# A change to a kernel

A Trainium2 kernel in Tile for eight cores. Each change is traced through the code before it is run; then its result is given, and at the end why.

## The inputs

From the reference program:

~~~python
D_MODEL = 1024
BATCH = 1
SEQ = 256
DEPTH = 1
MOBA_HEADS = 8
MOBA_HEAD_DIM = 128
MOBA_WIDTH = MOBA_HEADS * MOBA_HEAD_DIM
MOBA_BLOCK = 256
MOBA_TOPK = 3
MOBA_QUERY_CHUNK = 64
DN_HEADS = 8
DN_KEY_DIM = 128
DN_VALUE_DIM = 128
DN_QK = DN_HEADS * DN_KEY_DIM
DN_V = DN_HEADS * DN_VALUE_DIM
DN_CONV = 4
DN_CHUNK = 64
IN_SIZES = (MOBA_WIDTH, MOBA_WIDTH, MOBA_WIDTH, DN_QK, DN_QK, DN_V, DN_V, DN_HEADS, DN_HEADS, D_MODEL, D_MODEL)
IN_WIDTH = sum(IN_SIZES)
N_EXPERTS = 64
N_GROUPS = 8
TOPK_GROUPS = 4
TOP_K = 8
EXPERT_DIM = 256
SHARED_DIM = 256
ROUTED_SCALE = 2.5
DISPATCH_BLOCK = 128
LN_EPS = 1e-5
RMS_EPS = 1e-6
L2_EPS = 1e-6
DEEPNORM_ALPHA = (2 * DEPTH) ** 0.25
DEEPNORM_BETA = (8 * DEPTH) ** -0.25
kernel_name = "moba_gdn_gated_merge_moe_deepnorm"
_drawn_inputs = setup_float32
def setup_float32(seed: int = 0) -> dict:
    key = jax.random.key(0)
    ks = jax.random.split(key, 24)
    def nrm(k, shape, scale):
        return jax.random.normal(k, shape, jnp.float32) * scale
    dt = jnp.exp(jax.random.uniform(ks[4], (DEPTH, DN_HEADS), jnp.float32, math.log(1e-3), math.log(1e-1)))
    return {
        "x": nrm(ks[0], (BATCH, SEQ, D_MODEL), 1.0),
        "w_in": nrm(ks[1], (DEPTH, D_MODEL, IN_WIDTH), D_MODEL ** -0.5),
        "dn_conv_w": nrm(ks[2], (DEPTH, DN_CONV, 2 * DN_QK + DN_V), DN_CONV ** -0.5),
        "dn_a_log": jnp.log(jax.random.uniform(ks[3], (DEPTH, DN_HEADS), jnp.float32, 1.0, 16.0)),
        "dn_dt_bias": jnp.log(jnp.expm1(dt)),
        "dn_norm_w": 1.0 + nrm(ks[5], (DEPTH, DN_VALUE_DIM), 0.02),
        "w_branch_a": nrm(ks[6], (DEPTH, MOBA_WIDTH, D_MODEL), MOBA_WIDTH ** -0.5),
        "w_branch_b": nrm(ks[7], (DEPTH, DN_V, D_MODEL), DN_V ** -0.5),
        "w_out": nrm(ks[8], (DEPTH, D_MODEL, D_MODEL), D_MODEL ** -0.5 * DEEPNORM_BETA),
        "ln1_g": 1.0 + nrm(ks[9], (DEPTH, D_MODEL), 0.02),
        "ln1_b": nrm(ks[10], (DEPTH, D_MODEL), 0.02),
        "w_router": nrm(ks[11], (DEPTH, D_MODEL, N_EXPERTS), D_MODEL ** -0.5),
        "router_bias": nrm(ks[12], (DEPTH, N_EXPERTS), 0.01),
        "w_gate_e": nrm(ks[13], (DEPTH, N_EXPERTS, D_MODEL, EXPERT_DIM), D_MODEL ** -0.5),
        "w_up_e": nrm(ks[14], (DEPTH, N_EXPERTS, D_MODEL, EXPERT_DIM), D_MODEL ** -0.5),
        "w_down_e": nrm(ks[15], (DEPTH, N_EXPERTS, EXPERT_DIM, D_MODEL), EXPERT_DIM ** -0.5 * DEEPNORM_BETA),
        "w_gate_s": nrm(ks[16], (DEPTH, D_MODEL, SHARED_DIM), D_MODEL ** -0.5),
        "w_up_s": nrm(ks[17], (DEPTH, D_MODEL, SHARED_DIM), D_MODEL ** -0.5),
        "w_down_s": nrm(ks[18], (DEPTH, SHARED_DIM, D_MODEL), SHARED_DIM ** -0.5 * DEEPNORM_BETA),
        "ln2_g": 1.0 + nrm(ks[19], (DEPTH, D_MODEL), 0.02),
        "ln2_b": nrm(ks[20], (DEPTH, D_MODEL), 0.02),
    }
def setup_float32(seed=0):
    import zlib
    import numpy as np
    out = dict(_drawn_inputs(seed))
    spreads = {}
    factors = {'dn_norm_w': 2.895, 'ln2_g': 2.837, 'ln2_b': 2.949}
    for name, (base, spread) in spreads.items():
        noise = np.random.default_rng([zlib.crc32(name.encode()), seed]).standard_normal(out[name].shape)
        drawn = base * np.exp(spread * noise) if base else spread * noise
        out[name] = __import__('jax').numpy.asarray(drawn.astype(out[name].dtype))
    for name, factor in factors.items():
        out[name] = (out[name] * factor).astype(out[name].dtype)
    return out
def setup_inputs():
    return {k: jnp.asarray(v).astype(jnp.bfloat16) for k, v in setup_float32(0).items()}
~~~

## The kernel

This version passes the check below. Parts that the changes do not touch are left out, as marked.

~~~python
from concourse import bass, mybir
dt = mybir.dt
BF = dt.bfloat16
F32 = dt.float32
AF = mybir.ActivationFunctionType
OP = mybir.AluOpType
AX = mybir.AxisListType
G8 = [list(range(8))]
ALPHA = 2.0 ** 0.25
S8 = ("core_a", "core_b", "hbm")
CAP = 56
SL = 64
MORE = 256 - CAP
DEPTH_Q = 6
DEPTH_S = 8
def input_shard_spec():
    return {
        "w_gate_e": (None, S8, None, None),
        "w_up_e": (None, S8, None, None),
        "w_down_e": (None, S8, None, None),
        "dn_a_log": (None, S8),
        "dn_dt_bias": (None, S8),
# ... lines 23 to 29 left out
def kernel(tc, ins, outs):
    nc = tc.nc
    V, A, T, P, SP = nc.vector, nc.scalar, nc.tensor, nc.gpsimd, nc.sync
    pid = SP.partition_id()
    pid_v = V.partition_id()
    SYNC = mybir.DependencyInfo(mybir.DependencyClass.Sync, mybir.DependencyReason.DATA)
    NOSYNC = mybir.DependencyInfo(mybir.DependencyClass.NoSync, mybir.DependencyReason.DATA)
    def after(b, a, info=NOSYNC):
        tc.add_manual_dep(b.ins, a.ins.name, info, reason="order")
    with tc.sbuf_pool(name="sb", bufs=1) as sb, tc.psum_pool(name="ps", bufs=1) as psp:
        def st(shape, dtype, name, **kw):
            return sb.tile(shape, dtype, name=name, **kw)
        NB = {"dn": 4, "at": 2, "g": 2}
        def ps(tag, shape, dtype=F32):
            return psp.tile(shape, dtype, name="ps_" + tag, tag=tag, bufs=NB[tag])
        chain = [None]
        def order(i):
            if chain[0] is not None:
                if chain[0] != "first":
                    after(i, chain[0])
                chain[0] = i
            return i
        def mm(o, l, r, start=True, stop=True):
            return order(T.matmul(o, lhsT=l, rhs=r, start=start, stop=stop))
        def tp(o, i, n=None):
            idn = ident if i.dtype == BF else identf
            return order(T.transpose(out=o, in_=i, identity=idn[:] if n is None else idn[0:n, 0:n]))
        hist = []
        def load(o, i, throttle=0):
            d = SP.dma_start(out=o, in_=i)
            if throttle:
                after(d, hist[-throttle], SYNC)
                after(d, hist[-1])
            hist.append(d)
            return d
# ... lines 65 to 68 left out
        COL = {"qa": 0, "ka": 1024, "va": 2048, "qb": 3072, "kb": 4096, "vb": 5120, "zb": 6144, "ga": 7184, "gb": 8208}
        W = {}
# ... lines 71 to 78 left out
        def loadw(n):
            load(W[n], w_in[:, bass.ds(pid * 128 + COL[n], 128)].rearrange("(k p) c -> p k c", p=128))
# ... lines 81 to 84 left out
        A.dma_start(out=wab[:], in_=w_in[:, 7168:7184].rearrange("(k p) c -> p k c", p=128))
        alg = st([128, 2], BF, "alg")
        A.dma_start(out=alg[:, 0:1], in_=ins["dn_a_log"][0:1, :].to_broadcast([128, 1]))
        A.dma_start(out=alg[:, 1:2], in_=ins["dn_dt_bias"][0:1, :].to_broadcast([128, 1]))
# ... lines 89 to 91 left out
        gbq = st([128, 4, 256], BF, "gbq")
        def loadgb(i, n):
            SP.dma_start(out=gb4[:, i], in_=ins[n][0].rearrange("(j n) -> j n", n=256))
# ... lines 95 to 108 left out
        def loadbr(n):
            load(wbr[n][:], ins["w_branch_" + n][0].rearrange("(p t) c -> p t c", t=8), DEPTH_S)
# ... lines 111 to 130 left out
        ident = st([128, 128], BF, "ident")
        P.memset(ident[:], 1.0)
        P.affine_select(out=ident[:], in_=ident[:], pattern=[[-1, 128]], compare_op=OP.is_equal, fill=0.0, base=0, channel_multiplier=1)
# ... lines 134 to 140 left out
        P.affine_select(out=triub[:], in_=onesb[:], pattern=[[1, 128]], compare_op=OP.is_ge, fill=0.0, base=0, channel_multiplier=-1)
        NEG = -1.0e6
        mk_ji = st([128, 128], BF, "mk_ji")
        P.affine_select(out=mk_ji[:], in_=zerob[:], pattern=[[1, 128]], compare_op=OP.is_ge, fill=NEG, base=0, channel_multiplier=-1)
        half = st([128, 32], F32, "half")
        V.memset(half[:], 0.5)
        nhalf = st([128, 32], F32, "nhalf")
        V.memset(nhalf[:], -0.5)
        LV = [1, 2, 4, 8, 16, 32, 64]
# ... lines 150 to 163 left out
        P.affine_select(out=mk_qk[:], in_=zerob[:], pattern=[[-1, 128]], compare_op=OP.is_ge, fill=NEG, base=0, channel_multiplier=1)
        selj = st([4, 128], BF, "selj")
        P.affine_select(out=selj[:], in_=onesb[0:4], pattern=[[1, 128]], compare_op=OP.is_ge, fill=0.0, base=0, channel_multiplier=-32)
        P.affine_select(out=selj[:], in_=selj[:], pattern=[[-1, 128]], compare_op=OP.is_ge, fill=0.0, base=31, channel_multiplier=32)
        cp = [V.tensor_copy, A.copy]
        TS = [slice(0, 128), slice(128, 256)]
# ... lines 170 to 172 left out
        def xT(k, sl=slice(0, 256)):
            return xT2[k // 4][:, k % 4, sl]
# ... lines 175 to 190 left out
        V.tensor_copy(out=vec[:], in_=pv[:])
        diag = [st([128, 4, 128], BF, "diag%d" % s) for s in range(3)]
        def mkdiag(s, eng):
            return [eng.tensor_scalar(out=diag[s][:, j], in0=ident[:], scalar1=vec[:, 4 * s + j:4 * s + j + 1], scalar2=None, op0=OP.mult) for j in range(4)]
        def projT(n, tag="g"):
            p = ps(tag, [128, 256])
            for k in range(8):
                mm(p[:], W[n][:, k], xT(k), k == 0, k == 7)
            return p
        def projtm(n, tag):
            p = ps(tag, [128, 2, 128])
            for t in range(2):
                for k in range(8):
                    mm(p[:, t], xT(k, TS[t]), W[n][:, k], k == 0, k == 7)
            return p
        algf = st([128, 2], F32, "algf")
        after(V.tensor_copy(out=algf[:], in_=alg[:]), i_xt[0])
        sx = st([128, 2, 2], F32, "sx")
        V.tensor_scalar_add(out=sx[:, 0], in0=pab[:, :, bass.ds(pid_v, 1)].rearrange("p t o -> p (t o)"), scalar1=algf[:, 1:2])
        V.tensor_scalar_mul(out=sx[:, 1], in0=pab[:, :, bass.ds(pid_v + 8, 1)].rearrange("p t o -> p (t o)"), scalar1=-1.0)
# ... lines 211 to 221 left out
        A.activation(out=sn[:], in_=sn[:], func=AF.Exp)
# ... lines 223 to 227 left out
        V.tensor_copy(out=cb[1][:, 3:], in_=pk[:])
        V.scalar_tensor_tensor(out=sx[:], in0=sx[:], scalar=0.0, in1=sn[:], op0=OP.max, op1=OP.add)
        gneg = st([128, 2], F32, "gneg")
        V.tensor_scalar(out=gneg[:], in0=sx[:, 0], scalar1=ea[:], scalar2=-1.0, op0=OP.mult, op1=OP.mult)
        ghl = [st([128, 2], BF, "ghl%d" % i) for i in range(2)]
        V.tensor_copy(out=ghl[0][:], in_=gneg[:])
        i_g = V.tensor_tensor(out=ghl[1][:], in0=gneg[:], in1=ghl[0][:], op=OP.subtract)
        def silu2(dst, p, th):
            i = A.activation(out=th[:], in_=p, func=AF.Tanh, scale=0.5)
            after(i, tl1)
            return V.scalar_tensor_tensor(out=dst, in0=th[:], scalar=1.0, in1=p, op0=OP.add, op1=OP.mult)
        def conv_cm(s, tag):
            p = ps(tag, [128, 256])
            for j in range(4):
                mm(p[:], diag[s][:, j], cb[s][:, j:j + 256], j == 0, j == 3)
            return p
# ... lines 244 to 252 left out
        V.tensor_copy(out=gc[:], in_=pgc[:])
        ngc = st([128, 2], F32, "ngc")
        V.tensor_scalar_mul(out=ngc[:], in0=gc[:, 0], scalar1=-1.0)
# ... lines 256 to 273 left out
        EX = [st([128, 128], F32, "EX%d" % t) for t in range(2)]
# ... lines 275 to 279 left out
        V.tensor_scalar_mul(out=ex[:, 0:2], in0=sx[:, 1], scalar1=-1.0)
        V.tensor_copy(out=ex[:, 2:3], in_=gc[:, 0, 1:2])
        V.tensor_tensor(out=ex[:, 3:4], in0=gc[:, 1, 0:1], in1=gc[:, 0, 0:1], op=OP.subtract)
# ... lines 283 to 289 left out
        V.tensor_scalar_add(out=nk[:], in0=pss[:], scalar1=4e-6)
        rb = st([128, 2], F32, "rb")
        V.reciprocal(out=rb[:], in_=nk[:])
        nrb = st([128, 2], F32, "nrb")
        V.scalar_tensor_tensor(out=nrb[:], in0=rb[:], scalar=-1.0, in1=ex[:, 0:2], op0=OP.mult, op1=OP.mult)
        NLT = st([128, 2, 128], BF, "NLT")
        for t in range(2):
            V.scalar_tensor_tensor(out=NLT[:, t], in0=pkk[t][:], scalar=nrb[:, t:t + 1], in1=EX[t][:], op0=OP.mult, op1=OP.mult)
        NL = {}
# ... lines 299 to 305 left out
        TT = [TT1[:, t] for t in range(2)]
        Tn = [None, None]
        X = [None, None]
        V.tensor_tensor(out=rb[:], in0=rb[:], in1=ex[:, 0:2], op=OP.mult)
        snk = st([128, 2], F32, "snk")
        P.tensor_tensor(out=snk[:], in0=nk[:], in1=half[:, 0:2], op=OP.pow)
# ... lines 312 to 314 left out
        A.copy(out=ktok[:], in_=pt[:])
        p = projT("vb", "at")
        A.copy(out=cb[2][:, 3:], in_=p[:])
# ... lines 318 to 321 left out
        RV = [RV0[:], RV1[:].rearrange("p a b -> p (a b)")]
# ... lines 323 to 330 left out
        def f_cq():
            pq = conv_cm(0, "g")
            silu2(qT[:], pq[:], st([128, 256], F32, "thq", tag="th", bufs=2))
            yield
        def f_q():
# ... lines 336 to 351 left out
            EQ = st([128, 128], F32, "EQ")
# ... lines 353 to 369 left out
        def f_n64():
            pn_ = ps("g", [128, 1])
            mm(pn_[:], normw[:], onesb[0:1, 0:1])
            A.activation(out=nwc[:], in_=pn_[:], func=AF.Copy, scale=0.5)
            for t in range(2):
                p = ps("g", [128, 128], BF)
                tp(p[:], NL[64][:, t])
                n = st([128, 128], BF, "N64_%d" % t)
                cp[t](out=n[:], in_=p[:])
                N64.append(n)
            yield
        def f_proj(n, fin):
            p = ps("at", [128, 256])
            for k in range(8):
                mm(p[:], W[n][:, k], xT(k), k == 0, k == 7)
                if k in (2, 5):
                    yield
            fin(p)
            yield
        def f_qa():
            return f_proj("qa", lambda p: A.activation(out=qaT[:], in_=p[:], func=AF.Copy, scale=128 ** -0.5))
        def f_ka():
            return f_proj("ka", lambda p: V.tensor_copy(out=kaT[:], in_=p[:]))
        def f_va():
            p = ps("g", [128, 2, 128])
            for t in range(2):
                for k in range(8):
                    mm(p[:, t], xT(k, TS[t]), W["va"][:, k], k == 0, k == 7)
                if t == 0:
                    yield
            A.copy(out=va[:], in_=p[:])
            yield
# ... lines 402 to 414 left out
        PT = st([128, 3, 128], BF, "PT")
        def f_pt(t):
            PTp = ps("at", [128, 2, 128], BF)
            for k in range(t + 1):
                tp(PTp[:, k], pn[t][:, k * 128:(k + 1) * 128])
            return V.tensor_copy(out=PT[:, t:2 * t + 1], in_=PTp[:, 0:t + 1])
        yaT = st([128, 256], BF, "yaT")
        def f_ya():
            pya = ps("at", [128, 2, 128])
            mm(pya[:, 0], va[:, 0], PT[:, 0])
            mm(pya[:, 1], va[:, 0], PT[:, 1], True, False)
            mm(pya[:, 1], va[:, 1], PT[:, 2], False, True)
            A.copy(out=yaT[:], in_=pya[:].rearrange("p a b -> p (a b)"))
        pz = [None]
        def f_z(t, lo=None):
            if t == 0:
                pz[0] = ps("g", [128, 2, 128])
            for k in range(lo or 0, 8 if lo is None else lo + 4):
                mm(pz[0][:, t], xT(k, TS[t]), W["zb"][:, k], k == 0, k == 7)
        def f_gate(n):
            p = projT(n)
            g = st([128, 256], BF, "tg" + n)
            i = A.activation(out=g[:], in_=p[:], func=AF.Tanh, scale=0.5)
            after(i, tl1)
            tg.append(g)
            return i
# ... lines 441 to 447 left out
        after(A.copy(out=cb[0][:, 3:], in_=pqb[:]), i_tn)
        def fillers():
            yield from f_cq()
            yield from f_v()
            yield from f_qa()
            yield from f_n64()
            yield from f_q()
            yield from f_ka()
            yield from f_va()
        fill = fillers()
        for b in LV[1:-1]:
# ... lines 459 to 465 left out
            if not last:
# ... lines 467 to 470 left out
                for t in range(2):
                    mm(p[t][:], TT[t], X[t][:], False, True)
                for t in range(2):
                    Tn[t] = st([128, 128], BF, "Tn%d_%d" % (b, t), tag="Tn%d" % t, bufs=2)
                    cp[t](out=Tn[t][:], in_=p[t][:])
                    Tn[t] = Tn[t][:]
            else:
                next(fill, None)
            p = [ps("dn", [128, 128]) for t in range(2)]
            for t in range(2):
                mm(p[t][:], ident[:], TT[t], True, False)
                mm(p[t][:], X[t][:], TT[t], False, True)
            for t in range(2):
                TT[t] = st([128, 128], BF, "TT%d_%d" % (b, t), tag="TT%d" % t, bufs=2)
                cp[t](out=TT[t][:], in_=p[t][:])
                TT[t] = TT[t][:]
            next(fill, None)
        U1, MT, Us = [], [], []
        for t in range(2):
# ... lines 490 to 497 left out
            cp[t](out=MT[t][:], in_=p2[:])
        next(fill, None)
        next(fill, None)
        for t in range(2):
            n = 128 * (t + 1)
            p = ps("dn", [128, 256])
            mm(p[:, 0:n], ident[:], U1[t][:], True, False)
            mm(p[:, 0:n], MT[t][:], U1[t][:], False, True)
            Us.append(st([128, n], BF, "Us_%d" % t))
            if t == 0:
                V.tensor_scalar_mul(out=Us[t][:], in0=p[:, 0:n], scalar1=rb[:, t:t + 1])
            else:
                A.activation(out=Us[t][:], in_=p[:, 0:n], func=AF.Copy, scale=rb[:, t:t + 1])
        next(fill, None)
        f_s()
        pS = ps("dn", [128, 128])
        mm(pS[:], kd[:], Us[0][:])
        S1 = st([128, 128], BF, "S1")
        A.copy(out=S1[:], in_=pS[:])
# ... lines 517 to 519 left out
        V.tensor_tensor(out=QpT[:], in0=qE[:], in1=pW[:], op=OP.subtract)
        po = [ps("dn", [128, 128]) for t in range(2)]
        mm(po[0][:], AT[0][:], Us[0][:])
        mm(po[1][:], AT[1][:], Us[1][:, 0:128], True, False)
        for _ in fill:
            pass
        mm(po[1][:], QpT[:], S1[:], False, True)
        f_z(0)
        f_pt(0)
# ... lines 529 to 533 left out
        so = st([128, 2], F32, "so")
        osq = st([128, 2, 128], F32, "osq")
        osq1 = st([128, 128], F32, "osq1")
        A.activation(out=osq[:, 0], in_=po[0][:], func=AF.Square, accum_out=so0[:])
        i_osq1 = A.activation(out=osq1[:], in_=po[1][:], func=AF.Square, accum_out=so1[:])
        for t in range(2):
            V.scalar_tensor_tensor(out=so[:, t:t + 1], in0=(so0, so1)[t][:], scalar=1.0 / 128, in1=eq[:, t:t + 1], op0=OP.mult, op1=OP.add)
        i_so = P.tensor_tensor(out=so[:], in0=so[:], in1=nhalf[:, 0:2], op=OP.pow)
        after(silu2(zn[:], pz[0][:], st([128, 2, 128], F32, "thz", tag="th", bufs=2)), i_pt)
        yb = st([128, 2, 128], BF, "yb")
# ... lines 544 to 558 left out
        V.tensor_copy(out=vl[:].rearrange("p (i j c) -> p i j c", i=2, j=4), in_=pl2[:].rearrange("p i c j -> p i j c"))
        axo = st([128, 256], F32, "axo")
        P.tensor_scalar(out=axo[:], in0=xown[:], scalar1=ALPHA, scalar2=None, op0=OP.mult)
        axh = [st([128, 256], BF, "axh%d" % i) for i in range(2)]
        P.tensor_copy(out=axh[0][:], in_=axo[:])
        i_ax = P.tensor_tensor(out=axh[1][:], in0=axo[:], in1=axh[0][:], op=OP.subtract)
        identf = st([128, 128], F32, "identf")
        after(P.tensor_copy(out=identf[:], in_=ident[:]), i_ax)
        fold = st([128, 16], BF, "fold")
        V.tensor_reduce(out=fold[:], in_=ident[:].rearrange("p (r q) -> p q r", r=8), axis=AX.X, op=OP.max)
        own = [st([128, 16, 2], BF, "own%d" % t) for t in range(2)]
        for t in range(2):
            after(P.memset(own[t][:], 0.0), i_ax)
            P.tensor_copy(out=own[t][:, :, t], in_=fold[:])
        blkj = st([128, 4, 32], F32, "blkj")
        after(P.memset(blkj[:], 0.0), i_ax)
        for j in range(-3, 4):
            P.affine_select(out=blkj[:], in_=blkj[:], pattern=[[-32, 4], [-1, 32]], compare_op=OP.not_equal, fill=0.25, base=32 * j, channel_multiplier=1)
        iota1 = st([128, CAP], BF, "iota1")
        after(P.iota(iota1[:], pattern=[[1, CAP]], base=1, channel_multiplier=0, allow_small_or_imprecise_dtypes=True), i_ax)
        trius = st([128, 128], BF, "trius")
        after(P.affine_select(out=trius[:], in_=onesb[:], pattern=[[1, 128]], compare_op=OP.is_gt, fill=0.0, base=0, channel_multiplier=-1), i_ax)
        hx = [st([128, 2, 128], BF, "h%d" % i) for i in range(4)]
        for i in range(4):
            after(P.memset(hx[i][:], 0.0), i_ax)
        wge, wue, wde = [], [], []
        for e in range(8):
# ... lines 586 to 588 left out
            wde.append(we[:, 4096:6144].rearrange("p (k c) -> p k c", k=2))
        h0 = len(hist)
        def load_gu(e):
            for w, n in ((wge, "w_gate_e"), (wue, "w_up_e")):
                for h in range(4):
                    load(w[e][:, 2 * h:2 * h + 2], ins[n][0, e][256 * h:256 * h + 256].rearrange("(k p) c -> p k c", p=128), DEPTH_Q)
        def load_d(e, f):
            for h in range(2):
                load(wde[e][:, h, f * 512:(f + 1) * 512], ins["w_down_e"][0, e][128 * h:128 * h + 128, f * 512:(f + 1) * 512], DEPTH_Q)
# ... lines 598 to 603 left out
        for f in range(2):
            for e in (6, 7):
                load_d(e, f)
        after(hist[h0 + 16], i_ybT, SYNC)
        tls = A.preload_act_table_set("sigmoid_and_others")
        after(tls, i_gates)
        after(tls, i_osq1)
        def send(k, o, i, **kw):
            inc = cc.remote_dma_broadcast_einops(o, i, remote_sem=cc.sems[k], **kw)
            def wait():
                cc.wait_inc(cc.sems[k], inc, acquire=[o])
            return wait
        Y = {"a": st([128, 8, 256], BF, "Ya", tag="q0"), "b": st([128, 8, 256], BF, "Yb", tag="q2")}
        xw = st([128, 2, 1024], BF, "xw")
        xt = st([128, 2, 1024], BF, "xt")
        Wt = st([128, 2, 8], F32, "Wt")
        ws = st([128, 2], F32, "ws")
        rbf = st([128, 16, 256], BF, "rbf", tag="q8a")
        rb8 = rbf[:, 0:8]
        fin = [rbf[:, 8 + 2 * j:10 + 2 * j] for j in range(4)]
        blk1 = tc.collective(replica_groups=G8, shared_outs=[Y["a"][:], Y["b"][:], xw[:], xt[:], Wt[:], ws[:], rbf[:]], sems=11)
        cc = blk1.__enter__()
        wait_a = send(0, Y["a"][:], yaT[:], repeat="R (p t) f -> S (R p) t f", sizes={"t": 8})
        wait_b = send(1, Y["b"][:], ybT[:], repeat="R (p t) f -> S (R p) t f", sizes={"t": 8})
        wait_a()
        wait_b()
        for g in tg:
            V.tensor_scalar(out=g[:], in0=g[:], scalar1=0.5, scalar2=0.5, op0=OP.mult, op1=OP.add)
        own = [o[:].rearrange("p a b -> p (a b)") for o in own]
        pbr = []
        for n in ("a", "b"):
# ... lines 635 to 638 left out
        for f in range(2):
            p = ps("dn", [128, 512])
            mm(p[:], selj[:], gb4[:, 2 * f:2 * f + 2].rearrange("p a b -> p (a b)"))
            A.copy(out=gbq[:, 2 * f:2 * f + 2], in_=p[:].rearrange("p (a b) -> p a b", a=2))
        ma = st([128, 256], F32, "ma", tag="osq")
        V.tensor_tensor(out=ma[:], in0=tg[0][:], in1=pbr[0][:], op=OP.mult)
        mb = st([128, 256], F32, "mb", tag="zn")
        mg = [st([128, 128], BF, "mg%d" % t) for t in range(2)]
        for t in range(2):
            i = V.tensor_tensor(out=mb[:, t::2], in0=tg[1][:, t::2], in1=pbr[1][:, t::2], op=OP.mult)
            if t == 1:
                after(i, i_mg)
            i_mg = V.tensor_tensor(out=mg[t][:], in0=ma[:, t::2], in1=mb[:, t::2], op=OP.add)
        pm = st([128, 2, 1024], BF, "pm", tag="q0")
        incw = 0
        for t in range(2):
            for f in range(2):
                p = ps("dn", [128, 512])
                mm(p[:], mg[t][:], wout[:, f * 512:(f + 1) * 512])
                i_pm = cp[f](out=pm[:, t, f * 512:(f + 1) * 512], in_=p[:])
                if f == 0 and t == 1:
                    after(hist[h0 + 26], i_pm, SYNC)
            incw += cc.remote_dma_broadcast_einops(xw[:, t], pm[:, t], remote_sem=cc.sems[2], rearrange="R (S p) f -> S (R p) f", sizes={"S": 8})
        cc.wait_inc(cc.sems[2], incw, acquire=[xw[:]])
        wr = st([128, 8, 64], F32, "wr", tag="q2k0")
        P.tensor_tensor(out=wr[:], in0=wr_b[:], in1=vl[:, 0:8].unsqueeze(2).to_broadcast([128, 8, 64]), op=OP.mult)
        bb = st([128, 8, 32], BF, "bb", tag="NL8")
        P.tensor_copy(out=bb[:], in_=vl[:, 8:16].unsqueeze(2).to_broadcast([128, 8, 32]))
        rbias = st([32, 64], F32, "rbias")
        rmin = st([32, 1], F32, "rmin")
        i_rm = V.tensor_reduce(out=rmin[:], in_=rbias_b[:], axis=AX.X, op=OP.min)
        V.tensor_scalar(out=rbias[:], in0=rbias_b[:], scalar1=rmin[:], scalar2=1.0, op0=OP.subtract, op1=OP.add)
        after(i_rm, i_ybT)
        wrh = st([128, 2, 8, 64], BF, "wrh")
        P.tensor_copy(out=wrh[:, 0], in_=wr[:])
        P.tensor_tensor(out=wrh[:, 1], in0=wr[:], in1=wrh[:, 0], op=OP.subtract)
        pG = ps("g", [32, 2, 64])
        for d in range(16):
            mm(pG[:, 0], onesb[:, 0:32], wrh[:, d // 8, d % 8], d == 0, d == 15)
        for d in range(8):
            mm(pG[:, 1], bb[:, d], wr_b[:, d], d == 0, d == 7)
        GB = st([32, 2, 64], F32, "GB", tag="NL1")
        A.mul(out=GB[:, 0], in_=pG[:, 0], mul=-1.0)
        A.copy(out=GB[:, 1], in_=pG[:, 1])
        hold = [None]
        def norm_head(pre, z):
            bs = st([128, 6], F32, pre + "bs")
            V.bn_stats(out=bs[:], in_=z[:])
            mv = st([128, 2], F32, pre + "mv")
            V.bn_aggr(out=mv[:], in_=bs[:])
            V.scalar_tensor_tensor(out=mv[:, 1:2], in0=mv[:, 0:1], scalar=mv[:, 0:1], in1=mv[:, 1:2], op0=OP.mult, op1=OP.add)
            p4 = ps("at", [128, 2])
            mm(p4[:], blkj[:].rearrange("p a b -> p (a b)"), mv[:])
            ms = st([128, 1], F32, pre + "ms")
            V.tensor_copy(out=ms[:], in_=p4[:, 0:1])
            nv = st([128, 2], F32, pre + "nv")
            V.tensor_scalar(out=nv[:, 0:1], in0=p4[:, 0:1], scalar1=p4[:, 0:1], scalar2=-1e-5, op0=OP.mult, op1=OP.add)
            hold[0] = V.tensor_scalar(out=nv[:, 1:2], in0=p4[:, 1:2], scalar1=nv[:, 0:1], scalar2=1e-5, op0=OP.subtract, op1=OP.max)
            rs = st([128, 1], F32, pre + "rs")
            P.tensor_tensor(out=rs[:], in0=nv[:, 1:2], in1=nhalf[:, 0:1], op=OP.pow)
            return ms, rs
        def norm_mid(pre, z, ms, g):
            zc = st([128, 256], F32, pre + "zc", tag="zn")
            after(V.scalar_tensor_tensor(out=zc[:], in0=z[:], scalar=ms[:], in1=g, op0=OP.subtract, op1=OP.mult), hold[0])
            return zc
        def norm_end(zc, rs, b, o):
            return V.scalar_tensor_tensor(out=o[:], in0=zc[:], scalar=rs[:], in1=b, op0=OP.mult, op1=OP.add)
        px = [ps(n, [128, 256]) for n in ("g", "dn")]
        for p in px:
            for i in range(2):
                mm(p[:], ident[:], axh[i][:], i == 0, False)
        pwm = ps("at", [128, 512])
        for i in range(4):
            mm(pwm[:], wout[:, 0:128], wout[:, 0:512], True, True)
        for p in px:
            for t in range(2):
                for j in range(4):
                    mm(p[32 * j:32 * j + 32], own[t], xw[:, t, 256 * j:256 * j + 256], False, t == 1)
        z1 = st([128, 256], F32, "z1")
        A.copy(out=z1[:], in_=px[0][:])
        pzT = ps("g", [128, 2, 128])
        for c in range(2):
            tp(pzT[:, c], z1[:, c::2])
        ms1, rs1 = norm_head("n1", px[1])
        zT = [st([128, 2, 128], BF, "zT%d" % i) for i in range(2)]
        A.copy(out=zT[0][:], in_=pzT[:])
        V.tensor_tensor(out=zT[1][:], in0=pzT[:], in1=zT[0][:], op=OP.subtract)
        pl = ps("dn", [32, 64])
        i = 0
        for a, b in ((0, 0), (0, 1), (1, 0)):
            for d in range(8):
                mm(pl[:], zT[a][:, d % 2, 32 * (d // 2):32 * (d // 2) + 32], wrh[:, b, d], i == 0, i == 23)
                i += 1
        pwm = ps("at", [128, 512])
        for i in range(10):
            mm(pwm[:], wout[:, 0:128], wout[:, 0:512], True, True)
        zc1 = norm_mid("n1", z1, ms1, gbq[:, 0])
        lg = st([32, 64], F32, "lg")
        lb = st([32, 64], F32, "lb")
        V.scalar_tensor_tensor(out=lg[:], in0=GB[:, 0], scalar=ms1[0:32, 0:1], in1=pl[:], op0=OP.mult, op1=OP.add)
        i_lb = V.scalar_tensor_tensor(out=lb[:], in0=lg[:], scalar=rs1[0:32], in1=GB[:, 1], op0=OP.mult, op1=OP.add)
        x1o = st([128, 256], BF, "x1o", tag="NL16")
        after(norm_end(zc1, rs1, gbq[:, 1], x1o), i_lb)
        incx = 0
        for j in range(4):
            incx += cc.remote_dma_broadcast_einops(xt[:, :, 256 * j:256 * j + 256], x1o[32 * j:32 * j + 32], remote_sem=cc.sems[3], repeat="R (p t) f -> S (R p) t f", sizes={"t": 2})
        x1a = st([128, 256], BF, "x1a", tag="NL32")
        P.tensor_scalar(out=x1a[:], in0=x1o[:], scalar1=ALPHA, scalar2=None, op0=OP.mult)
        sc = st([32, 64], F32, "sc")
        i_rsig = A.activation(out=sc[:], in_=lb[:], func=AF.Sigmoid)
        after(i_rsig, tls)
        tl2 = A.preload_act_table_set("silu_and_others")
        after(tl2, i_rsig)
        ch = st([32, 8, 8], F32, "ch")
        V.tensor_tensor(out=ch[:], in0=sc[:].rearrange("p (a b) -> p a b", a=8), in1=rbias[:].rearrange("p (a b) -> p a b", a=8), op=OP.add)
        top = st([32, 8, 8], F32, "top")
        for g in range(8):
            i_top = V.max(out=top[:, g], in_=ch[:, g])
        after(hist[h0 + 38], i_lb, SYNC)
        gs = st([32, 8], F32, "gs")
        V.tensor_tensor(out=gs[:], in0=top[:, :, 0], in1=top[:, :, 1], op=OP.add)
        gt = st([32, 8], F32, "gt")
        V.max(out=gt[:], in_=gs[:])
        i_ch = V.scalar_tensor_tensor(out=ch[:], in0=gs[:].unsqueeze(2).to_broadcast([32, 8, 8]), scalar=gt[:, 3:4], in1=ch[:], op0=OP.is_ge, op1=OP.mult)
        after(hist[h0 + 40], i_ch, SYNC)
        chf = ch[:].rearrange("p a b -> p (a b)")
        V.max(out=gt[:], in_=chf)
        rw = st([32, 64], F32, "rw")
        rsum = st([32, 1], F32, "rsum")
        V.scalar_tensor_tensor(out=rw[:], in0=chf, scalar=gt[:, 7:8], in1=sc[:], op0=OP.is_ge, op1=OP.mult, accum_out=rsum[:])
        wait_w = send(4, Wt[:], rw[:], rearrange="R (p t) (S e) -> S (R p) t e", sizes={"t": 2, "S": 8})
        wait_s = send(10, ws[:], rsum[:], repeat="R (p t) o -> S (R p) (t o)", sizes={"t": 2})
        cc.wait_inc(cc.sems[3], incx, acquire=[xt[:]])
        wait_w()
        x1T = [st([128, 4, 256], BF, "x1T%d" % h, tag="q1%d" % h) for h in range(2)]
        for h in range(2):
            for t in range(2):
                p = ps("dn", [128, 4, 128], BF)
                for k in range(4):
                    tp(p[:, k], xt[:, t].rearrange("p (q k) -> p k q", k=8)[:, 4 * h + k])
                cp[h](out=x1T[h][:, :, t * 128:(t + 1) * 128], in_=p[:])
        psh = ps("dn", [64, 256])
        def shared(lo):
            for k in range(lo, lo + 4):
                for j, w in enumerate((wgs, wus)):
                    mm(psh[32 * j:32 * j + 32], w[:, k], x1T[k // 4][:, k % 4], k == 0, k == 7)
        mk = st([128, 2, 8], BF, "mk")
        V.tensor_scalar(out=mk[:], in0=Wt[:], scalar1=0.0, scalar2=None, op0=OP.is_gt)
        pp = ps("g", [128, 2, 8])
        mm(pp[:, 0], trius[:], mk[:, 0])
        mm(pp[:, 1], onesb[:], mk[:, 0], True, False)
        mm(pp[:, 1], trius[:], mk[:, 1], False, True)
        pos = st([128, 2, 8], BF, "pos")
        V.scalar_tensor_tensor(out=pos[:], in0=pp[:], scalar=1.0, in1=mk[:], op0=OP.add, op1=OP.mult)
        A.copy(out=wds[64:128], in_=wds[0:64])
        shared(0)
        shared(4)
        sg = st([64, 256], F32, "sgs", tag="diag2")
        i = A.activation(out=sg[32:64], in_=psh[0:32], func=AF.Silu)
        after(i, tl2)
        NS = 8 * CAP
        S = [st([128, 8, SL], BF, "Sel%d" % t, tag="diag%d" % t) for t in range(2)]
# ... lines 801 to 804 left out
        V.tensor_tensor(out=hs[32:64], in0=sg[32:64], in1=psh[32:64], op=OP.mult)
# ... lines 806 to 809 left out
        for g in range(4):
            pgs = [ps(("at", "g")[d], [128, NS]) for d in range(2)]
            for t in range(2):
                for d in range(2):
                    dd = 2 * g + d
                    mm(pgs[d][:].rearrange("p (e c) -> p e c", e=8), xt[:, t, dd * 128:(dd + 1) * 128], S[t][:, :, 0:CAP], t == 0, t == 1)
            for d in range(2):
                cp[d](out=xg[:, 2 * g + d], in_=pgs[d][:])
# ... lines 818 to 821 left out
        maxi = st([1, 1], dt.int32, "maxi")
        after(V.tensor_reduce(out=maxi[:], in_=pcn[:], axis=AX.X, op=OP.max), i_sel)
        after(V.tensor_copy(out=cnti[:], in_=pcn[:]), i_sel)
        wait_s()
        rc = st([128, 2], F32, "rc")
        after(V.reciprocal(out=rc[:], in_=ws[:]), i_sel)
        Wb = st([128, 2, 8], F32, "Wb")
        for t in range(2):
            V.tensor_scalar(out=Wb[:, t], in0=Wt[:, t], scalar1=rc[:, t:t + 1], scalar2=2.5, op0=OP.mult, op1=OP.mult)
        Sw = [st([128, 8, SL], BF, "Sw%d" % t, tag="pr%d" % t) for t in range(2)]
        for t in range(2):
            P.tensor_tensor(out=Sw[t][:], in0=S[t][:], in1=Wb[:, t].unsqueeze(2).to_broadcast([128, 8, SL]), op=OP.mult)
        def gate_up(e, between=None):
            i, q = e // 2, e % 2
            pg = ps("at", [128, 4, CAP])
            for j, w in enumerate((wge, wue)):
                for m in range(2):
                    for k in range(8):
                        mm(pg[:, 2 * j + m], w[e][:, k, m * 128:(m + 1) * 128], xg[:, k, e * CAP:(e + 1) * CAP], k == 0, k == 7)
                if j == 0 and between:
                    between()
            sg = st([128, 2, CAP], F32, "sg%d" % e, tag="sge", bufs=2)
            A.activation(out=sg[:], in_=pg[:, 0:2], func=AF.Silu)
            V.tensor_tensor(out=hx[i][:, :, q * SL:q * SL + CAP], in0=sg[:], in1=pg[:, 2:4], op=OP.mult)
        yy = {}
        def down(i, a=(0, 1)):
            if 0 in a:
                yy[i] = [st([128, 512], BF, "y%d_%d" % (i, f), tag=("th", "y1")[f], bufs=2) for f in range(2)]
            n = 2 if i == 3 else 1
            for f in a:
                for h in range(n):
                    c = slice(h * 256, h * 256 + 512 // n)
                    p = ps(("g", "at")[h], [128, 512 // n])
                    for m in range(2):
                        for q in range(2):
                            mm(p[q * 64:(q + 1) * 64], hx[i][:, m, q * SL:(q + 1) * SL], wde[2 * i + q][:, m, f * 512 + c.start:f * 512 + c.stop], m == 0, m == 1)
                    cp[f if n == 1 else h](out=yy[i][f][:, c], in_=p[:])
        def combine(i, a=(0, 1)):
            for t in a:
                for f in range(2):
                    tt, ff = (f, t) if i >= 2 else (t, f)
                    mm(pc[tt, ff][:], ST[:, i, TS[tt]], yy[i][ff][:], False, i == 3)
        ST = st([128, 4, 256], BF, "ST", tag="q2k0")
        for t in range(2):
# ... lines 866 to 874 left out
        for t in range(2):
            for f in range(2):
                pc[t, f] = ps("dn", [128, 512])
                g = slice(64 * t + 32 * f, 64 * t + 32 * f + 32)
                mm(pc[t, f][:], hs[g, TS[t]], wds[g], True, False)
        gate_up(3)
        combine(0)
# ... lines 882 to 889 left out
        def limit(ap, engines=mybir.ALL_ENGINES):
            return nc.values_load(ap, engines=engines, min_val=0, max_val=256, skip_runtime_bounds_check_because="a count of 256 tokens")
        chain[0] = None
        HM = MORE // 2
        most = limit(maxi[0:1, 0:1])
        with tc.If(most > CAP, preferred_fallthrough_block=False):
            iotax = st([128, MORE], BF, "iotax", tag="NL2")
            P.iota(iotax[:], pattern=[[1, MORE]], base=CAP + 1, channel_multiplier=0, allow_small_or_imprecise_dtypes=True)
            posf = st([128, 2, 8], F32, "posf")
            V.tensor_copy(out=posf[:], in_=pos[:])
# ... lines 900 to 902 left out
            with tc.For_i(0, 8) as e:
                with tc.If(limit(cnti[0:1, bass.ds(e, 1)]) > CAP):
# ... lines 905 to 914 left out
                    for d in range(8):
                        p = ps("g", [128, MORE])
                        for t in range(2):
                            mm(p[:], xt[:, t, d * 128:(d + 1) * 128], So[t], t == 0, t == 1)
                        V.tensor_copy(out=xg[:, d, 0:MORE], in_=p[:])
                    for m in range(2):
                        pg = ps("at", [128, 2, MORE])
                        for j, w in enumerate((wge, wue)):
                            for k in range(8):
                                mm(pg[:, j], w[0][:, k, m * 128:(m + 1) * 128], xg[:, k, 0:MORE], k == 0, k == 7)
                        sg = st([128, MORE], F32, "sgm%d" % m, tag="osq")
                        A.activation(out=sg[:], in_=pg[:, 0], func=AF.Silu)
                        V.tensor_tensor(out=hm[:, m], in0=sg[:], in1=pg[:, 1], op=OP.mult)
                    for c in range(2):
# ... lines 929 to 933 left out
                    for f in range(2):
                        for t in range(2):
                            for c in range(2):
                                mm(pc[t, f][:], ST[0:HM, c, TS[t]], yy[1 + c][f][0:HM], False, False)
        chain[0] = "first"
        part = [st([128, 2, 512], BF, "part%d" % f, tag=("q0", "q2")[f]) for f in range(2)]
        down(3)
        for f in range(2):
            combine(3, (f,))
            for t in range(2):
                cp[t](out=part[f][:, t], in_=pc[t, f][:])
            for j in (2 * f, 2 * f + 1):
                inc = cc.remote_dma_broadcast_einops(rb8[:, 2 * j:2 * j + 2], part[f][:, :, 256 * (j % 2):256 * (j % 2) + 256], remote_sem=cc.sems[5], rearrange="R (S p) t n -> S (R p) t n", sizes={"S": 8})
        cc.wait_inc(cc.sems[5], 4 * inc, acquire=[rb8])
        pz2 = ps("g", [128, 256])
        mm(pz2[:], ident[:], x1a[:], True, False)
        pwm = ps("at", [128, 512])
        for i in range(8):
            mm(pwm[:], wge[0][:, 0, 0:128], wge[0][:, 0:2].rearrange("p k c -> p (k c)"), True, True)
        for t in range(2):
            for j in range(4):
                mm(pz2[32 * j:32 * j + 32], own[t], rb8[:, 2 * j + t], False, t == 1)
        ms2, rs2 = norm_head("n2", pz2)
        x2 = st([128, 256], BF, "x2")
        norm_end(norm_mid("n2", pz2, ms2, gbq[:, 2]), rs2, gbq[:, 3], x2)
        incs = [cc.remote_dma_broadcast_einops(fin[j], x2[32 * j:32 * j + 32], remote_sem=cc.sems[6 + j], repeat="R (p t) f -> S (R p) t f", sizes={"t": 2}) for j in range(4)]
        of = outs[0][0].rearrange("(p t) f -> p t f", t=2)
        for j in range(4):
            cc.wait_inc(cc.sems[6 + j], incs[j], acquire=[fin[j]])
            (A, SP)[j % 2].dma_start(out=of[:, :, 256 * j:256 * j + 256], in_=fin[j])
        blk1.__exit__(None, None, None)
~~~

## The check

Each version is built for the chip and then run in the instruction-level simulator with its race detector on. The run must end, and the outputs must be finite and agree with the reference within bounds. A version can fail by a data race, a semaphore race, a deadlock, NaN or inf, wrong values, a read of memory that it has not written, or a refusal by the build. The simulator fills memory that was never written with NaN and refuses most reads of bytes that still belong to an earlier tile. Tile gives a tile its slot at its first write; tiles of one tag take their slots in the order in which the code first writes them, while other ready work may be reordered; a deadlock over slots is found when the kernel is built.

## Change 1, to the kernel above

~~~diff
--- before.py
+++ after.py
@@ -573,7 +573,7 @@
         blkj = st([128, 4, 32], F32, "blkj")
         after(P.memset(blkj[:], 0.0), i_ax)
         for j in range(-3, 4):
-            P.affine_select(out=blkj[:], in_=blkj[:], pattern=[[-32, 4], [-1, 32]], compare_op=OP.not_equal, fill=0.25, base=32 * j, channel_multiplier=1)
+            P.affine_select(out=blkj[:], in_=blkj[:], pattern=[[-32, 4], [-1, 32]], compare_op=OP.not_equal, fill=1.0 / 1024, base=32 * j, channel_multiplier=1)
         iota1 = st([128, CAP], BF, "iota1")
         after(P.iota(iota1[:], pattern=[[1, CAP]], base=1, channel_multiplier=0, allow_small_or_imprecise_dtypes=True), i_ax)
         trius = st([128, 128], BF, "trius")
@@ -621,7 +621,7 @@
         rbf = st([128, 16, 256], BF, "rbf", tag="q8a")
         rb8 = rbf[:, 0:8]
         fin = [rbf[:, 8 + 2 * j:10 + 2 * j] for j in range(4)]
-        blk1 = tc.collective(replica_groups=G8, shared_outs=[Y["a"][:], Y["b"][:], xw[:], xt[:], Wt[:], ws[:], rbf[:]], sems=11)
+        blk1 = tc.collective(replica_groups=G8, shared_outs=[Y["a"][:], Y["b"][:], xw[:], xt[:], Wt[:], ws[:], rbf[:]], sems=13)
         cc = blk1.__enter__()
         wait_a = send(0, Y["a"][:], yaT[:], repeat="R (p t) f -> S (R p) t f", sizes={"t": 8})
         wait_b = send(1, Y["b"][:], ybT[:], repeat="R (p t) f -> S (R p) t f", sizes={"t": 8})
@@ -650,7 +650,7 @@
                 after(i, i_mg)
             i_mg = V.tensor_tensor(out=mg[t][:], in0=ma[:, t::2], in1=mb[:, t::2], op=OP.add)
         pm = st([128, 2, 1024], BF, "pm", tag="q0")
-        incw = 0
+        incw = [0, 0]
         for t in range(2):
             for f in range(2):
                 p = ps("dn", [128, 512])
@@ -658,8 +658,7 @@
                 i_pm = cp[f](out=pm[:, t, f * 512:(f + 1) * 512], in_=p[:])
                 if f == 0 and t == 1:
                     after(hist[h0 + 26], i_pm, SYNC)
-            incw += cc.remote_dma_broadcast_einops(xw[:, t], pm[:, t], remote_sem=cc.sems[2], rearrange="R (S p) f -> S (R p) f", sizes={"S": 8})
-        cc.wait_inc(cc.sems[2], incw, acquire=[xw[:]])
+            incw[t] = cc.remote_dma_broadcast_einops(xw[:, t], pm[:, t], remote_sem=cc.sems[(2, 11)[t]], rearrange="R (S p) f -> S (R p) f", sizes={"S": 8})
         wr = st([128, 8, 64], F32, "wr", tag="q2k0")
         P.tensor_tensor(out=wr[:], in0=wr_b[:], in1=vl[:, 0:8].unsqueeze(2).to_broadcast([128, 8, 64]), op=OP.mult)
         bb = st([128, 8, 32], BF, "bb", tag="NL8")
@@ -681,28 +680,28 @@
         A.mul(out=GB[:, 0], in_=pG[:, 0], mul=-1.0)
         A.copy(out=GB[:, 1], in_=pG[:, 1])
         hold = [None]
-        def norm_head(pre, z):
-            bs = st([128, 6], F32, pre + "bs")
-            V.bn_stats(out=bs[:], in_=z[:])
-            mv = st([128, 2], F32, pre + "mv")
-            V.bn_aggr(out=mv[:], in_=bs[:])
-            V.scalar_tensor_tensor(out=mv[:, 1:2], in0=mv[:, 0:1], scalar=mv[:, 0:1], in1=mv[:, 1:2], op0=OP.mult, op1=OP.add)
+        def norm_head(pre, za, zb):
+            su = st([128, 1], F32, pre + "su")
+            hold[0] = V.tensor_reduce(out=su[:], in_=za, axis=AX.X, op=OP.add)
+            sq = st([128, 1], F32, pre + "sq")
+            A.activation(out=st([128, 256], F32, pre + "qq", tag="osq")[:], in_=zb, func=AF.Square, accum_out=sq[:])
             p4 = ps("at", [128, 2])
-            mm(p4[:], blkj[:].rearrange("p a b -> p (a b)"), mv[:])
+            mm(p4[:, 0:1], blkj[:].rearrange("p a b -> p (a b)"), su[:])
+            mm(p4[:, 1:2], blkj[:].rearrange("p a b -> p (a b)"), sq[:])
+            return p4
+        def norm_var(pre, p4):
             ms = st([128, 1], F32, pre + "ms")
             V.tensor_copy(out=ms[:], in_=p4[:, 0:1])
             nv = st([128, 2], F32, pre + "nv")
             V.tensor_scalar(out=nv[:, 0:1], in0=p4[:, 0:1], scalar1=p4[:, 0:1], scalar2=-1e-5, op0=OP.mult, op1=OP.add)
             hold[0] = V.tensor_scalar(out=nv[:, 1:2], in0=p4[:, 1:2], scalar1=nv[:, 0:1], scalar2=1e-5, op0=OP.subtract, op1=OP.max)
-            rs = st([128, 1], F32, pre + "rs")
-            P.tensor_tensor(out=rs[:], in0=nv[:, 1:2], in1=nhalf[:, 0:1], op=OP.pow)
-            return ms, rs
+            return ms, nv[:, 1:2]
         def norm_mid(pre, z, ms, g):
             zc = st([128, 256], F32, pre + "zc", tag="zn")
             after(V.scalar_tensor_tensor(out=zc[:], in0=z[:], scalar=ms[:], in1=g, op0=OP.subtract, op1=OP.mult), hold[0])
             return zc
-        def norm_end(zc, rs, b, o):
-            return V.scalar_tensor_tensor(out=o[:], in0=zc[:], scalar=rs[:], in1=b, op0=OP.mult, op1=OP.add)
+        def norm_end(zc, rs, b, o, op=OP.mult):
+            return V.scalar_tensor_tensor(out=o[:], in0=zc[:], scalar=rs[:], in1=b, op0=op, op1=OP.add)
         px = [ps(n, [128, 256]) for n in ("g", "dn")]
         for p in px:
             for i in range(2):
@@ -710,8 +709,9 @@
         pwm = ps("at", [128, 512])
         for i in range(4):
             mm(pwm[:], wout[:, 0:128], wout[:, 0:512], True, True)
-        for p in px:
-            for t in range(2):
+        for t in range(2):
+            cc.wait_inc(cc.sems[(2, 11)[t]], incw[t], acquire=[xw[:, t]])
+            for p in px:
                 for j in range(4):
                     mm(p[32 * j:32 * j + 32], own[t], xw[:, t, 256 * j:256 * j + 256], False, t == 1)
         z1 = st([128, 256], F32, "z1")
@@ -719,10 +719,19 @@
         pzT = ps("g", [128, 2, 128])
         for c in range(2):
             tp(pzT[:, c], z1[:, c::2])
-        ms1, rs1 = norm_head("n1", px[1])
+        p41 = norm_head("n1", px[1][:], z1[:])
         zT = [st([128, 2, 128], BF, "zT%d" % i) for i in range(2)]
         A.copy(out=zT[0][:], in_=pzT[:])
         V.tensor_tensor(out=zT[1][:], in0=pzT[:], in1=zT[0][:], op=OP.subtract)
+        ms1, nv1 = norm_var("n1", p41)
+        rs1 = st([128, 1], F32, "n1rs")
+        P.tensor_tensor(out=rs1[:], in0=nv1, in1=nhalf[:, 0:1], op=OP.pow)
+        zc1 = norm_mid("n1", z1, ms1, gbq[:, 0])
+        x1o = st([128, 256], BF, "x1o", tag="NL16")
+        i_x1 = norm_end(zc1, rs1, gbq[:, 1], x1o)
+        incx = 0
+        for j in range(4):
+            incx += cc.remote_dma_broadcast_einops(xt[:, :, 256 * j:256 * j + 256], x1o[32 * j:32 * j + 32], remote_sem=cc.sems[3], repeat="R (p t) f -> S (R p) t f", sizes={"t": 2})
         pl = ps("dn", [32, 64])
         i = 0
         for a, b in ((0, 0), (0, 1), (1, 0)):
@@ -732,16 +741,10 @@
         pwm = ps("at", [128, 512])
         for i in range(10):
             mm(pwm[:], wout[:, 0:128], wout[:, 0:512], True, True)
-        zc1 = norm_mid("n1", z1, ms1, gbq[:, 0])
         lg = st([32, 64], F32, "lg")
         lb = st([32, 64], F32, "lb")
         V.scalar_tensor_tensor(out=lg[:], in0=GB[:, 0], scalar=ms1[0:32, 0:1], in1=pl[:], op0=OP.mult, op1=OP.add)
         i_lb = V.scalar_tensor_tensor(out=lb[:], in0=lg[:], scalar=rs1[0:32], in1=GB[:, 1], op0=OP.mult, op1=OP.add)
-        x1o = st([128, 256], BF, "x1o", tag="NL16")
-        after(norm_end(zc1, rs1, gbq[:, 1], x1o), i_lb)
-        incx = 0
-        for j in range(4):
-            incx += cc.remote_dma_broadcast_einops(xt[:, :, 256 * j:256 * j + 256], x1o[32 * j:32 * j + 32], remote_sem=cc.sems[3], repeat="R (p t) f -> S (R p) t f", sizes={"t": 2})
         x1a = st([128, 256], BF, "x1a", tag="NL32")
         P.tensor_scalar(out=x1a[:], in0=x1o[:], scalar1=ALPHA, scalar2=None, op0=OP.mult)
         sc = st([32, 64], F32, "sc")
@@ -754,7 +757,7 @@
         top = st([32, 8, 8], F32, "top")
         for g in range(8):
             i_top = V.max(out=top[:, g], in_=ch[:, g])
-        after(hist[h0 + 38], i_lb, SYNC)
+        after(hist[h0 + 36], i_x1, SYNC)
         gs = st([32, 8], F32, "gs")
         V.tensor_tensor(out=gs[:], in0=top[:, :, 0], in1=top[:, :, 1], op=OP.add)
         gt = st([32, 8], F32, "gt")
@@ -943,19 +946,27 @@
             for t in range(2):
                 cp[t](out=part[f][:, t], in_=pc[t, f][:])
             for j in (2 * f, 2 * f + 1):
-                inc = cc.remote_dma_broadcast_einops(rb8[:, 2 * j:2 * j + 2], part[f][:, :, 256 * (j % 2):256 * (j % 2) + 256], remote_sem=cc.sems[5], rearrange="R (S p) t n -> S (R p) t n", sizes={"S": 8})
-        cc.wait_inc(cc.sems[5], 4 * inc, acquire=[rb8])
-        pz2 = ps("g", [128, 256])
-        mm(pz2[:], ident[:], x1a[:], True, False)
+                inc = cc.remote_dma_broadcast_einops(rb8[:, 2 * j:2 * j + 2], part[f][:, :, 256 * (j % 2):256 * (j % 2) + 256], remote_sem=cc.sems[(5, 12)[f]], rearrange="R (S p) t n -> S (R p) t n", sizes={"S": 8})
+        A.preload_act_table_set("sqrt_and_others")
+        pz2 = [ps("g", [128, 256]) for _ in range(2)]
+        mm(pz2[0][:], ident[:], x1a[:], True, False)
+        for h in range(2):
+            mm(pz2[1][64 * h:64 * h + 64], ident[:, 64 - 64 * h:128 - 64 * h], x1a[:], h == 0, False)
         pwm = ps("at", [128, 512])
         for i in range(8):
             mm(pwm[:], wge[0][:, 0, 0:128], wge[0][:, 0:2].rearrange("p k c -> p (k c)"), True, True)
-        for t in range(2):
-            for j in range(4):
-                mm(pz2[32 * j:32 * j + 32], own[t], rb8[:, 2 * j + t], False, t == 1)
-        ms2, rs2 = norm_head("n2", pz2)
+        for f in range(2):
+            cc.wait_inc(cc.sems[(5, 12)[f]], 2 * inc, acquire=[rb8[:, 4 * f:4 * f + 4]])
+            for t in range(2):
+                for z in range(2):
+                    for j in (2 * f, 2 * f + 1):
+                        o = 32 * ((j + 2 * z) % 4)
+                        mm(pz2[z][o:o + 32], own[t], rb8[:, 2 * j + t], False, t == 1)
+        ms2, nv2 = norm_var("n2", norm_head("n2", pz2[0][:], pz2[1][:]))
+        sd2 = st([128, 1], F32, "n2sd")
+        A.activation(out=sd2[:], in_=nv2, func=AF.Sqrt)
         x2 = st([128, 256], BF, "x2")
-        norm_end(norm_mid("n2", pz2, ms2, gbq[:, 2]), rs2, gbq[:, 3], x2)
+        norm_end(norm_mid("n2", pz2[0], ms2, gbq[:, 2]), sd2, gbq[:, 3], x2, OP.divide)
         incs = [cc.remote_dma_broadcast_einops(fin[j], x2[32 * j:32 * j + 32], remote_sem=cc.sems[6 + j], repeat="R (p t) f -> S (R p) t f", sizes={"t": 2}) for j in range(4)]
         of = outs[0][0].rearrange("(p t) f -> p t f", t=2)
         for j in range(4):
~~~

### Trace

1. The diff, in order.
- `blkj`: fill 0.25 becomes 1/1024.
- `sems=11` becomes 13.
- `xw` sends: one semaphore (2) becomes two (2 and 11), and the joint wait goes.
- `norm_head` is rewritten: a sum on V, a Square with `accum_out` on A (scratch tag `osq`), two matmuls into one `at` bank. `norm_var` is new, and `norm_end` takes an op.
- `px` loop: t is outermost, with one wait per t.
- n1: `zc1`, `x1o` and the `xt` sends move ahead of `pl`.
- Weight load gate: `h0 + 38` on `i_lb` becomes `h0 + 36` on `i_x1`.
- Tail: `rb8` arrives on semaphores 5 and 12. `pz2` becomes two `g` tiles, the second rotated by 64 partitions. A sqrt table, Sqrt and divide replace the pow.

2. `blkj`. `su` is a sum over 256 columns and `blkj` adds four partitions with equal p mod 32, so 4 × 256 = 1024 terms. The factor 1/1024 gives the mean, and the same factor on `sq` gives E[z²]. `blkj` is read only in `norm_head`. The values are right.

3. Semaphores. Indices reach 12, inside 13. `incw[0]` belongs to semaphore 2 and `incw[1]` to 11, each with one broadcast. In the tail, f=0 sends j=0,1 on 5 and f=1 sends j=2,3 on 12. Each wait is `2 * inc`, two equal broadcasts. The acquired slices are `rb8[:, 0:4]` and `rb8[:, 4:8]`, and the reads 2j+t are 0..3 for f=0 and 4..7 for f=1. For `xw`, t=0 is acquired before `xw[:, 0]` is read and t=1 before `xw[:, 1]`. Splitting the semaphores leaves no wait that another send can satisfy.

4. New `norm_head`. Does the second matmul into `p4` lose the first? Both use start=True on one bank. The Trainium skill's PSUM page says `first_mm` clears bits and not data; column 0 is complete and nothing more accumulates there. `norm_var` then reads both columns. The variance is max(E2 − (m² − 1e-5), 1e-5), positive for pow and for Sqrt. Each V operation takes one PSUM tensor; the scalar `p4[:, 0:1]` is a pointer scalar, and `pz2[0]` is the sole PSUM tensor of `zc`.

5. Tags. `osq` is written in the order `osq`, `ma`, n1 `qq`, `sgm`, n2 `qq`. The readers of `ma` are the `mg` adds, and `mg` feeds the `xw` sends that precede n1. On the printed lines `zn` goes `zn`, `mb`, n1 `zc`, n2 `zc`; `mb` is consumed likewise. `at` has two slots: the first `pwm`, `p41`, the second `pwm`, and the second needs only the first one's end. No slot cycle appears.

6. n1 moves. `i_x1` reads `zc1`, `rs1` and `gbq[:, 1]`, all produced before it. `hold[0]` is set in `norm_var` before `norm_mid` uses it. `lg` and `lb` still read `ms1` and `rs1`. Does load 36 waiting on `i_x1` close a cycle? Load 26 waits on `i_pm`, upstream of `xw`, and load 40 waits on `i_ch`, downstream of `pl`. `i_x1` lies between them and reads no expert weight in the printed lines, so the sequence 26, 36, 40 is monotone.

7. Layout of the rotated tile. For z=1, `o = 32 * ((j + 2) % 4)`: j=0 to 64, j=1 to 96, j=2 to 0, j=3 to 32. For `x1a`, h=0 takes `ident[:, 64:128]`, so output rows 0..63 hold `x1a` rows 64..127; h=1 takes `ident[:, 0:64]`, so rows 64..127 hold rows 0..63. The two agree. A shift of 64 keeps p mod 32, so `blkj` would place the square sums on the right tokens.

8. Start flags of the rotated tile. The line is `mm(pz2[1][64 * h:64 * h + 64], ident[:, 64 - 64 * h:128 - 64 * h], x1a[:], h == 0, False)`.
- h=0: start=True on partitions 0..63, quadrants 0 and 1.
- h=1: start=False on partitions 64..127, quadrants 2 and 3.
Does h=0 clear the bits for h=1? The PSUM page gives the zero region as the whole bank times the quadrants the matmul writes, so quadrants 2 and 3 keep their bits. The code's own groups fit that reading: in `down`, the matmuls for q=0 and q=1 at m=0 both start, and q=0 then accumulates at m=1. A start that cleared all partitions would lose q=0's first half.

9. What the bits hold. `pz2[0]` and `pz2[1]` take the two `g` slots. The last `g` tiles before them come from `down(3)`: n=2, and for each f, h=0 allocates `ps("g", [128, 256])`. Two values of f give two tiles, one per slot. Each is written on partitions 0..63 and 64..127, columns 0..255, with start at m=0, so bits in all four quadrants and those columns are set. Either slot therefore leaves quadrants 2 and 3 set, holding expert 7's down projection.

10. Does anything clear them in between? The first matmul into `pz2[0]` clears another bank. `pwm` is in `at`. The `own` matmuls all use start=False. The evacuating `cp` copies run on V or A, and the PSUM page says these engines do not change the bits. So h=1 adds `x1a` onto bytes of the earlier tile: an accumulating write that reads data which the new tile never wrote. All schedules meet it, since `chain` fixes the matmul order and the slot holders are fixed.

11. Consequence if nothing refuses the access: the Square over rows 64..127 includes y + z instead of z, so the variance of the second norm is off for all tokens whose stale rows are nonzero. That is finite and modest in size, a few percent at most in the scale, since only half of the features are affected. The stated simulator refuses reads of bytes that still belong to an earlier tile and follows the written-bits, so the refusal would come first.

12. Remaining places. The Square on `pz2[1]` and the `tensor_reduce` on `pz2[0]` touch different banks. A's scratch output is SBUF F32. The table preload has no ordering edge; it names a set, and the activation after it is Square and then Sqrt. The scalar engine page lists square among the cheap functions and sqrt as that set's anchor. `OP.divide` with pointer scalar `sd2` gives zc/σ + b, the intended expression.

13. Weighing. Semaphores, slots and the early n1 chain hold on the printed lines. The one fault is the missing start on partitions 64..127 of `pz2[1]`, met on every schedule. It is expected to appear as a read of another tile's PSUM bytes; should the simulator allow the accumulation, wrong values of a few percent would follow.

Verdict before the run: it reads memory that it has not written, or goes out of bounds (chance of passing: 14 in 100).

### Result

The version read memory that it had not written, or went out of bounds.

~~~text
concourse.bass_interp.WorkerFailure: Worker process crashed during simulation: 1 (exit code 1), 2 (exit code 1), 3 (exit code 1), 4 (exit code 1), 5 (exit code 1), 6 (exit code 1), 7 (exit code 1), 8 (exit code 1)
Worker 1 raised RuntimeError: Attempt to read data for psum tensor ps_g_1864 (id: 154) accessed memory that's potentially conflicting with
- ps_g_1838 (line 44, id: 151)
(The other workers' errors are in this exception's `raised`, and on stderr.)
~~~

## Trying a fix

Steps 8 to 10 found this. ps_g_1864 is likely pz2[1], and ps_g_1838, on its slot, the second `g` tile of down(3). The h=1 matmul needs its own start on partitions 64..127; h=0's start covers other quadrants. No other printed group lacks one.

~~~diff
--- before.py
+++ after.py
@@ -952,5 +952,5 @@
         mm(pz2[0][:], ident[:], x1a[:], True, False)
         for h in range(2):
-            mm(pz2[1][64 * h:64 * h + 64], ident[:, 64 - 64 * h:128 - 64 * h], x1a[:], h == 0, False)
+            mm(pz2[1][64 * h:64 * h + 64], ident[:, 64 - 64 * h:128 - 64 * h], x1a[:], True, False)
         pwm = ps("at", [128, 512])
         for i in range(8):
~~~

Both halves of pz2[1] now overwrite the older tile before the `own` matmuls add to them. The second start touches quadrants 2 and 3 only, as in `down`, so the first half keeps its bits. No tile, semaphore or wait is added. What remains is what the crash hid: the Square and Sqrt on the tail, the two late waits, and the bounds on the values. Each reads right on the printed lines. Chance of passing: 88 in 100.

The patched version stopped with an error in the simulator.

~~~text
concourse.bass_interp.WorkerFailure: Worker process crashed during simulation: 1 (exit code 1), 2 (exit code 1), 3 (exit code 1), 5 (exit code 1), 6 (exit code 1), 7 (exit code 1), 8 (exit code 1)
Worker 1 raised NotImplementedError: DVE TensorScalarPtr wait:S[Activation_88]>=89 out=[dt.bfloat16@x2_1910_set:[[256, 128], [1, 256]]] in=[dt.float32@n2zc_1911_set:[[256, 128], [1, 256]], dt.float32@n2sd_1908_set:[[1, 128], [1, 1]], dt.bfloat16@gbq_121_set+768:[[1024, 128], [1, 256]]] op0=AluOpType.divide reverse0=False op1=AluOpType.add reverse1=False apply_transpose=False is_tensor_scalar_addr=False is_scalar_tensor_tensor=True is_tensor_tensor_scan=False negate_second_output=False  update:S[DVE_88]++1 layer=timed_kernel: divide has no VectorE implementation on trn2 (neuron-cc rejects it);  [cut]
(The other workers' errors are in this exception's `raised`, and on stderr.)
~~~

### A second try, on top of the first

The first fault is gone: the run now passes both matmuls into pz2[1] and reaches x2, where a second fault that it hid shows. The message, cut at its end, names the V operation with out x2_1910, in n2zc_1911, pointer scalar n2sd_1908 and op0 divide, and says that divide has no VectorE implementation on trn2. That is norm_end's scalar_tensor_tensor with `OP.divide`, passed by the changed line that ends `x2, OP.divide)`; step 12 took it as valid. The repair has to supply zc/σ without that operation while keeping the Sqrt on A. `V.reciprocal` is already used on `nk` and `ws`, so sd2 can be inverted in place after the activation, and norm_end's default mult then gives zc · (1/σ) + b. No other printed line uses divide; n1 already multiplies by rs1.

~~~diff
--- before.py
+++ after.py
@@ -966,6 +966,7 @@
         sd2 = st([128, 1], F32, "n2sd")
         A.activation(out=sd2[:], in_=nv2, func=AF.Sqrt)
+        V.reciprocal(out=sd2[:], in_=sd2[:])
         x2 = st([128, 256], BF, "x2")
-        norm_end(norm_mid("n2", pz2[0], ms2, gbq[:, 2]), sd2, gbq[:, 3], x2, OP.divide)
+        norm_end(norm_mid("n2", pz2[0], ms2, gbq[:, 2]), sd2, gbq[:, 3], x2)
         incs = [cc.remote_dma_broadcast_einops(fin[j], x2[32 * j:32 * j + 32], remote_sem=cc.sems[6 + j], repeat="R (p t) f -> S (R p) t f", sizes={"t": 2}) for j in range(4)]
         of = outs[0][0].rearrange("(p t) f -> p t f", t=2)
~~~

The reciprocal waits for Sqrt and the final multiply waits for the reciprocal, both through sd2, so no manual edge is needed. The clamp at 1e-5 keeps sd2 positive, so nothing becomes infinite. No tile is added. The x2 broadcasts, the stores and the comparison of values lie beyond the point reached; the broadcasts and stores are unchanged, and rounding of the reciprocal is far below that of the bfloat16 output. Chance of passing: 91 in 100.

The patched version passed the check.

The run passed, which confirms the two hunks together; neither was shown to pass alone, and the patched version was not run on a chip. The patch cures both faults and adds no manual order. It gives up the fused divide for a reciprocal on V, and keeps the Sqrt, the rotated tile and the split waits. The first try's forecast left `OP.divide` out of what could still fail.

## Why change 1 failed

Two rules decide the case. The Trainium skill's PSUM page gives the first: a starting matmul clears written-bits for its bank only over the 32-partition quadrants it writes, and a matmul without start adds wherever a bit is set. Such an add reads the bank. Before the change, one start over all 128 partitions, `mm(pz2[:], ident[:], x1a[:], True, False)`, cleared every quadrant. By the same page a chip would add to the stale sums without an error and corrupt the second norm's variance (not run).

The second comes from the simulator's message: `divide` has no VectorE implementation on trn2, so `V.scalar_tensor_tensor` cannot take it as `op0`. Before the change the second norm raised the variance to the power -0.5 on P, and `norm_end` only multiplied and added. A Sqrt on A leaves σ instead of its inverse, so a supported operation such as `V.reciprocal` has to stand between it and that multiply.

The trace in hindsight. The verdict was right for the first fault. Steps 8 to 10 decided it: the start covers quadrants 0 and 1 only, and `down(3)` left bits in 2 and 3. The trace missed the second fault.

Step 12 accepts `OP.divide` because the expression is the intended one, and does not ask whether the engine has the operation. Step 13's "The one fault" is false for the same reason: the version had two, and the first hid the second.

Step 12 is also false where it says the page "lists square among the cheap functions". That list is relu, copy, identity and abs; square stands in the page's list of activation functions and in the 1 ULP row, so its presence in the sqrt set was assumed.

The "few percent" in steps 11 and 13 is a guess (not run). Step 6 closes on printed lines alone; the order of the loads is partly left out.

The patched version keeps the split semaphores, the early n1 chain, the rotated tile and the Sqrt, and passed with them.

To carry over. When one full-tile starting matmul is split into pieces over partitions, check that every 32-partition quadrant of the bank that the tile uses is covered by a start. A start on other quadrants leaves the bits and data of the slot's previous tile in place. When a change brings in a new operation, check also that the engine has it: a right expression is not enough, and an earlier fault can hide the refusal.
